# A change to a kernel

A Trainium2 kernel in Tile for eight cores. Each change is traced through the code before it is run; then its result is given, and at the end why.

## The inputs

From the reference program:

~~~python
D_MODEL = 1024
BATCH = 1
SEQ = 1024
DEPTH = 2
N_A_LAYERS = DEPTH // 2
N_B_LAYERS = DEPTH - N_A_LAYERS
EPS = 1e-6
A_HEADS = 8
A_DK = 128
A_DV = 256
A_QK_W = A_HEADS * A_DK
A_V_W = A_HEADS * A_DV
A_CONV_CH = 2 * A_QK_W + A_V_W
A_IN_W = A_CONV_CH + A_V_W + 2 * A_HEADS
CONV_W = 4
CHUNK = 64
B_Q_HEADS = 32
B_KV_HEADS = 4
B_GROUP = B_Q_HEADS // B_KV_HEADS
B_HD = 64
B_W = B_Q_HEADS * B_HD
B_KV_W = B_KV_HEADS * B_HD
WINDOW = 128
BLOCK = 128
N_BUCKETS = 32
MAX_DIST = 128
kernel_name = "yoco_gated_deltanet_swa_sink_hybrid"
_drawn_inputs = setup_float32
def setup_float32(seed: int = 0) -> dict:
    key = jax.random.key(0)
    ks = jax.random.split(key, 20)
    f = jnp.float32
    D = D_MODEL
    nA, nB = N_A_LAYERS, N_B_LAYERS
    def nrm(k, shape, scale):
        return jax.random.normal(k, shape, f) * scale
    dt = jnp.exp(jax.random.uniform(ks[5], (nA, A_HEADS), f, math.log(1e-3), math.log(1e-1)))
    return {
        "x": nrm(ks[0], (BATCH, SEQ, D), 1.0),
        "a_norm": 1.0 + nrm(ks[1], (nA, D), 0.02),
        "a_w_in": nrm(ks[2], (nA, D, A_IN_W), D ** -0.5),
        "a_conv": nrm(ks[3], (nA, CONV_W, A_CONV_CH), CONV_W ** -0.5),
        "a_A_log": jnp.log(jax.random.uniform(ks[4], (nA, A_HEADS), f, 1.0, 16.0)),
        "a_dt_bias": dt + jnp.log(-jnp.expm1(-dt)),
        "a_o_gain": 1.0 + nrm(ks[6], (nA, A_DV), 0.02),
        "a_w_out": nrm(ks[7], (nA, A_V_W, D), A_V_W ** -0.5),
        "kv_norm": 1.0 + nrm(ks[8], (D,), 0.02),
        "w_kv": nrm(ks[9], (D, 2 * B_KV_W), D ** -0.5),
        "k_gain": 1.0 + nrm(ks[10], (B_HD,), 0.02),
        "rel_bias": nrm(ks[11], (N_BUCKETS, B_Q_HEADS), 0.5),
        "b_norm": 1.0 + nrm(ks[12], (nB, D), 0.02),
        "b_w_in": nrm(ks[13], (nB, D, 2 * B_W), D ** -0.5),
        "b_q_gain": 1.0 + nrm(ks[14], (nB, B_HD), 0.02),
        "b_sinks": nrm(ks[15], (nB, B_Q_HEADS), 0.5),
        "b_w_out": nrm(ks[16], (nB, B_W, D), B_W ** -0.5),
    }
def setup_float32(seed=0):
    import zlib
    import numpy as np
    out = dict(_drawn_inputs(seed))
    spreads = {}
    factors = {'a_norm': 3.064,
     'a_o_gain': 5.371,
     'kv_norm': 8.0,
     'k_gain': 8.0,
     'b_norm': 8.0,
     'b_q_gain': 8.0,
     'b_sinks': 186.642}
    for name, (base, spread) in spreads.items():
        noise = np.random.default_rng([zlib.crc32(name.encode()), seed]).standard_normal(out[name].shape)
        drawn = base * np.exp(spread * noise) if base else spread * noise
        out[name] = __import__('jax').numpy.asarray(drawn.astype(out[name].dtype))
    for name, factor in factors.items():
        out[name] = (out[name] * factor).astype(out[name].dtype)
    return out
def setup_inputs():
    return {k: jnp.asarray(v).astype(jnp.bfloat16) for k, v in setup_float32(0).items()}
~~~

## The kernel

This version passes the check below.

~~~python
from contextlib import ExitStack
import numpy as np
import ml_dtypes
import concourse.bass as bass
from concourse import mybir
F32 = mybir.dt.float32
BF = mybir.dt.bfloat16
HF = mybir.dt.float16
I32 = mybir.dt.int32
AF = mybir.ActivationFunctionType
ALU = mybir.AluOpType
AX = mybir.AxisListType
NSYNC = mybir.DependencyInfo(mybir.DependencyClass.NoSync, mybir.DependencyReason.DATA)
EPS = 1e-6
NEG = -1e30
GRP = [list(range(8))]
def input_shard_spec():
    return {}
def _t5_bucket(dist):
    n = np.maximum(dist, 0)
    large = 16 + (np.log(np.maximum(n, 1) / 16) / np.log(128 / 16) * 16).astype(np.int64)
    large = np.minimum(large, 31)
    return np.where(n < 16, n, large).astype(np.int32)
def _consts():
    bf = ml_dtypes.bfloat16
    p = np.arange(128)
    ident = np.eye(128)
    low = (p[:, None] > p[None, :]).astype(np.float32)
    upi = (p[:, None] <= p[None, :]).astype(np.float32)
    masks = [ident, low, upi]
    for lv in range(7):
        b = 1 << lv
        same = (p[:, None] // (2 * b)) == (p[None, :] // (2 * b))
        m = same & ((p[:, None] // b) % 2 == 1) & ((p[None, :] // b) % 2 == 0)
        masks.append(m.astype(np.float32))
    cb = np.stack(masks, 1).reshape(128, -1).astype(np.float16)
    mA = np.where(p[None, :] < p[:, None], 0.0, 1e30)
    mP = np.where(p[None, :] >= p[:, None], 0.0, -1e30)
    cbb = np.concatenate([ident, ident[::-1], mA, mA, mP, mP], 1).astype(bf)
    cf = np.concatenate([upi, np.ones((128, 128))], 1).astype(np.float16)
    oh = np.zeros((32, 128))
    j = np.arange(128)
    oh[_t5_bucket(127 - j), j] = 1.0
    fl = np.zeros((8, 128), np.float32)
    fl[0] = NEG
    return cb, cbb, cf, oh.astype(bf), fl
def kernel(tc, ins, outs):
    nc = tc.nc
    V, S, G, T, SP = nc.vector, nc.scalar, nc.gpsimd, nc.tensor, nc.sync
    cb_np, cbb_np, cf_np, oh_np, fl_np = _consts()
    d_cb = nc.inline_tensor(cb_np, name="c_masks")
    d_cbb = nc.inline_tensor(cbb_np, name="c_perm")
    d_cf = nc.inline_tensor(cf_np, name="c_tri")
    d_oh = nc.inline_tensor(oh_np, name="c_onehot")
    d_fl = nc.inline_tensor(fl_np, name="c_flag")
    d_rt = nc.dram_tensor("rtab", [32, 384], BF, kind="Internal")
    def act_set(name):
        pre = S.preload_act_table_set(name)
        for i in group[0]:
            tc.add_manual_dep(pre.ins, i.ins.name, NSYNC, reason="table order")
        group[0] = []
        cur_set[0] = pre
        return pre
    cur_set = [None]
    def act(out, in_, func, **kw):
        i = S.activation(out, in_, func, **kw)
        if func in (AF.Copy, AF.Square):
            return i
        if cur_set[0] is not None:
            tc.add_manual_dep(i.ins, cur_set[0].ins.name, NSYNC, reason="table order")
        group[0].append(i)
        return i
    group = [[]]
    with tc.sbuf_pool(name="sb", bufs=1) as sb, ExitStack() as psA:
        pp = [psA.enter_context(tc.psum_pool(name="psA", bufs=1)), 2, 3]
        rot = [0]
        def ps(shape, dt=F32, s=None):
            if s is None:
                s = rot[0] % pp[1]
                rot[0] += 1
            return pp[0].tile(shape, dt, name=f"p{s}", tag=f"p{s}", bufs=pp[2])
        def psb(shape, dt=F32):
            return pp[0].tile(shape, dt, name="pbg", tag="pbg", bufs=2)
        KB = 1024
        regs = {"P": [0, 93.75 * KB], "X": [93.75 * KB, 117.75 * KB], "H": [117.75 * KB, 158.25 * KB], "L": [158.25 * KB, 207.75 * KB],
                "X2": [93.75 * KB, 117.75 * KB], "XB": [93.75 * KB, 117.75 * KB], "HB": [117.75 * KB, 158.25 * KB], "LB": [158.25 * KB, 207.75 * KB]}
        def st(shape, dt, name, reg="L", bufs=1, at=None):
            n = 1
            for d in shape[1:]:
                n *= d
            n *= 4 if dt == F32 else 2
            n = (n + 31) // 32 * 32
            if at is not None:
                return sb.tile(shape, dt, name=name, offset=at if isinstance(at, int) else offs[at][0])
            r = regs[reg]
            o = int(r[0])
            r[0] = o + n * bufs
            assert r[0] <= r[1], (name, reg, r)
            offs[name] = (o, n)
            if bufs > 1:
                return [sb.tile(shape, dt, name=f"{name}{b}", offset=o + b * n) for b in range(bufs)]
            return sb.tile(shape, dt, name=name, offset=o)
        offs = {}
        x_d = ins["x"][0, :, :].rearrange("(t p) d -> p t d", p=128)
        x = st([128, 8, 1024], BF, "x", "X")
        cb = st([128, 10, 128], HF, "cb", "P")
        cbb = st([128, 6, 128], BF, "cbb", "P")
        cf = st([128, 256], HF, "cf", "P")
        rows = st([16, 128], BF, "rows", "P")
        rowsN = st([8, 128], BF, "rowsN", "P")
        rows2 = st([20, 128], BF, "rows2", "P")
        d_cb3 = d_cb[:, :].rearrange("p (a b) -> p a b", a=10)
        d_cbb3 = d_cbb[:, :].rearrange("p (a b) -> p a b", a=6)
        G.dma_start(out=rowsN[:], in_=ins["a_norm"][0, :].rearrange("(k p) -> k p", p=128))
        pidG = G.partition_id()
        for ct, off in enumerate((pidG * 128, 1024 + pidG * 128, 2048 + pidG * 256, 2176 + pidG * 256)):
            G.dma_start(out=rows[4 * ct:4 * ct + 4, :], in_=ins["a_conv"][0, :, bass.ds(off, 128)])
        SP.dma_start(out=x[:, 0, :], in_=x_d[:, 0, :])
        SP.dma_start(out=cbb[:, 0, :], in_=d_cbb3[:, 0, :])
        SP.dma_start(out=cb[:, 0, :], in_=d_cb3[:, 0, :])
        for i in range(1, 4):
            SP.dma_start(out=x[:, i, :], in_=x_d[:, i, :])
        pid = SP.partition_id()
        wd = ins["a_w_in"][0, :, :].rearrange("(k p) c -> p k c", p=128)
        wA = st([128, 8, 512], HF, "wA", "H")
        wAs = st([128, 8, 512], BF, "wAs", at=int(regs["L"][0]))
        wZs = st([128, 8, 256], BF, "wZs", at=int(regs["L"][0]) + 8192)
        wZ = st([128, 8, 256], HF, "wZ", "H")
        wabs = st([128, 8, 2], BF, "wabs", "P")
        wab = st([128, 8, 2], HF, "wab", "P")
        SP.dma_start(out=wAs[:, :, 0:128], in_=wd[:, :, bass.ds(pid * 128, 128)])
        SP.dma_start(out=wAs[:, :, 128:256], in_=wd[:, :, bass.ds(1024 + pid * 128, 128)])
        SP.dma_start(out=wAs[:, :, 256:512], in_=wd[:, :, bass.ds(2048 + pid * 256, 256)])
        for i in range(4, 8):
            SP.dma_start(out=x[:, i, :], in_=x_d[:, i, :])
        SP.dma_start(out=wabs[:, :, 0:1], in_=wd[:, :, bass.ds(6144 + pid, 1)])
        SP.dma_start(out=wabs[:, :, 1:2], in_=wd[:, :, bass.ds(6152 + pid, 1)])
        hp = st([128, 2], BF, "hp", "P")
        SP.dma_start(out=hp[:, 0:1], in_=ins["a_A_log"][0:1, bass.ds(pid, 1)].to_broadcast([128, 1]))
        SP.dma_start(out=hp[:, 1:2], in_=ins["a_dt_bias"][0:1, bass.ds(pid, 1)].to_broadcast([128, 1]))
        SP.dma_start(out=cf[:], in_=d_cf[:, :])
        SP.dma_start(out=cbb[:, 1:6, :], in_=d_cbb3[:, 1:6, :])
        SP.dma_start(out=wZs[:], in_=wd[:, :, bass.ds(4096 + pid * 256, 256)])
        SP.dma_start(out=cb[:, 1:10, :], in_=d_cb3[:, 1:10, :])
        G.dma_start(out=rows2[0:8, :], in_=ins["kv_norm"][:].rearrange("(k p) -> k p", p=128))
        G.dma_start(out=rows2[8:16, :], in_=ins["b_norm"][0, :].rearrange("(k p) -> k p", p=128))
        G.dma_start(out=rows2[16:18, :], in_=ins["a_o_gain"][0, :].rearrange("(k p) -> k p", p=128))
        for j in range(2):
            G.dma_start(out=rows2[18:19, 64 * j:64 * j + 64], in_=ins["k_gain"][:].unsqueeze(0))
            G.dma_start(out=rows2[19:20, 64 * j:64 * j + 64], in_=ins["b_q_gain"][0:1, :])
        ident, mlow, mupi = cb[:, 0, :], cb[:, 1, :], cb[:, 2, :]
        snk = st([128, 32], BF, "snk", "P")
        SP.dma_start(out=snk[:], in_=ins["b_sinks"][0:1, :].to_broadcast([128, 32]))
        rb = st([32, 32], BF, "rb", "P")
        SP.dma_start(out=rb[:], in_=ins["rel_bias"][:, :])
        oh = st([32, 128], BF, "oh", "P")
        SP.dma_start(out=oh[:], in_=d_oh[:, :])
        flag = st([128, 1], F32, "flag", "P")
        SP.dma_start(out=flag[:], in_=d_fl[bass.ds(pid, 1), :].rearrange("a p -> p a"))
        xo = st([128, 1024], BF, "xo", "P")
        SP.dma_start(out=xo[:], in_=ins["x"][0, bass.ds(pid * 128, 128), :])
        wO = st([128, 16, 1024], BF, "wO", "P")
        wod = ins["a_w_out"][0, :, :].rearrange("(k p) c -> p k c", p=128)
        for i in range(4):
            SP.dma_start(out=wO[:, 4 * i:4 * i + 4, :], in_=wod[:, 4 * i:4 * i + 4, :])
        wKV = st([128, 8, 512], BF, "wKV", "P")
        SP.dma_start(out=wKV[:], in_=ins["w_kv"][:, :].rearrange("(k p) c -> p k c", p=128))
        wB = [st([128, 8, 512], BF, f"wB{n}", "P") for n in range(4, 8)] + [st([128, 8, 512], BF, "wB0", "P")]
        wB = wB[4:] + [None] * 3 + wB[:4]
        wbd = ins["b_w_in"][0, :, :].rearrange("(k p) c -> p k c", p=128)
        for i in (4, 5, 6, 7, 0):
            SP.dma_start(out=wB[i][:], in_=wbd[:, :, i * 512:(i + 1) * 512])
        eps = st([128, 4], F32, "eps", "P")
        V.memset(eps[:, 0:1], EPS)
        wz = st([128, 512], BF, "wz", "P")
        V.memset(wz[:], 0.0)
        wps = psb([128, 512])
        rT = st([128, 64], F32, "rT", "P")
        dg = st([128, 16, 128], HF, "dg", "H")
        def row_norm():
            pt = psb([128, 8], BF)
            T.transpose(pt[:], rowsN[:], cbb[0:8, 0, 0:8])
            V.tensor_copy(rT[:, 16:24], pt[:])
        def row_conv():
            pt = psb([128, 16], BF)
            after(T.transpose(pt[:], rows[:], cbb[0:16, 0, 0:16]), tl[3])
            V.tensor_copy(rT[:, 0:16], pt[:])
            for i in range(16):
                (V if i % 4 == 3 else G).tensor_scalar(out=dg[:, i, :], in0=ident, scalar1=rT[:, i:i + 1], scalar2=None, op0=ALU.mult)
        def foldZ():
            V.tensor_tensor(out=wab[:], in0=wabs[:], in1=rT[:, 16:24].unsqueeze(2).to_broadcast([128, 8, 2]), op=ALU.mult)
            for k in range(8):
                G.tensor_scalar(out=wZ[:, k, :], in0=wZs[:, k, :], scalar1=rT[:, 16 + k:17 + k], scalar2=None, op0=ALU.mult)
        kqP = st([128, 1], F32, "kqP", "P")
        def late_consts():
            pt = psb([128, 20], BF)
            T.transpose(pt[:], rows2[:], cbb[0:20, 0, 0:20])
            V.tensor_copy(rT[:, 24:44], pt[:])
            V.scalar_tensor_tensor(out=kqP[:], in0=rT[:, 42:43], scalar=0.125, in1=rT[:, 43:44], op0=ALU.mult, op1=ALU.mult)
            G.memset(rtab[:], NEG)
            pr = psb([32, 128])
            T.matmul(pr[:], lhsT=rb[:], rhs=oh[:], start=True, stop=True)
            V.tensor_copy(rtab[:, 128:256], pr[:])
            SP.dma_start(out=d_rt[:, :], in_=rtab[:])
            V.tensor_scalar(out=nsnk[:], in0=snk[:].rearrange("p (a e i) -> p a i e", a=2, e=2), scalar1=-1.0, scalar2=None, op0=ALU.mult)
        def foldB():
            for k in range(16):
                e = G if k % 4 == 3 else V
                after(e.tensor_scalar(out=wO[:, k, :].bitcast(HF), in0=wO[:, k, :], scalar1=rT[:, 40 + k % 2:41 + k % 2], scalar2=None, op0=ALU.mult), lastL[0] if e is G else lastU[0])
            for k in range(8):
                after(G.tensor_scalar(out=wKV[:, k, :].bitcast(HF), in0=wKV[:, k, :], scalar1=rT[:, 24 + k:25 + k], scalar2=None, op0=ALU.mult), lastL[0])
        lastL, lastU = [None], [None]
        act_set("natural_log_exp_and_others")
        rtab = st([32, 384], BF, "rtab_s", "P")
        nsnk = st([128, 2, 8, 2], F32, "nsnk", "P")
        def vrsqrt(out, in_, scale, n, nm_, e=EPS):
            t, i2, y = (st([128, n], F32, f"nw{nm_}{j}", "P") for j in range(3))
            V.tensor_scalar(out=t[:], in0=in_, scalar1=scale, scalar2=e, op0=ALU.mult, op1=ALU.add)
            V.tensor_scalar(out=y[:].bitcast(I32), in0=t[:].bitcast(I32), scalar1=1, scalar2=None, op0=ALU.logical_shift_right)
            V.tensor_scalar(out=y[:].bitcast(I32), in0=y[:].bitcast(I32), scalar1=-1.0, scalar2=1597463007.0, op0=ALU.mult, op1=ALU.add)
            for it in range(2):
                V.tensor_tensor(out=i2[:], in0=y[:], in1=y[:], op=ALU.mult)
                V.scalar_tensor_tensor(out=i2[:], in0=i2[:], scalar=-0.5, in1=t[:], op0=ALU.mult, op1=ALU.mult)
                V.scalar_tensor_tensor(out=out if it == 1 else y[:], in0=i2[:], scalar=1.5, in1=y[:], op0=ALU.add, op1=ALU.mult)
        hT = st([128, 8, 1024], BF, "hT", "H")
        ss = st([128, 8], F32, "ss", "P")
        rx = st([128, 8], F32, "rx", "P")
        rxh = st([128, 2, 8], BF, "rxh", "P")
        junk = st([128, 1024], HF, "junk", "X")
        junk2 = st([128, 1024], HF, "junk2", "X")
        rxB = st([128, 1024], F32, "rxB", "X")
        def warm(n):
            for i in range(n):
                T.matmul(wps[:], lhsT=wz[:, 0:128], rhs=wz[:], start=True, stop=True)
        def after(i, *js):
            for j in js:
                tc.add_manual_dep(i.ins, j.ins.name, NSYNC, reason="order")
            return i
        tl = [None] * 9
        def xT(t):
            for j in range(2):
                pt = ps([128, 4, 128], BF)
                for k in range(4):
                    tl[t] = T.transpose(pt[:, k, :], x[:, t, (4 * j + k) * 128:(4 * j + k + 1) * 128], cbb[:, 0, :])
                if j:
                    V.tensor_copy(hT[:, 4:8, t * 128:(t + 1) * 128], pt[:])
                else:
                    act(hT[:, 0:4, t * 128:(t + 1) * 128], pt[:], AF.Copy)
        def xsq(t):
            if t in (1, 3, 7):
                V.scalar_tensor_tensor(out=junk2[:], in0=x[:, t, :], scalar=1.0, in1=x[:, t, :], op0=ALU.mult, op1=ALU.mult, accum_out=ss[:, t:t + 1])
            else:
                act(junk[:], x[:, t, :], AF.Square, accum_out=ss[:, t:t + 1])
        def xnorm(h):
            sl = slice(4 * h, 4 * h + 4)
            act(rx[:, sl], ss[:, sl], AF.Ln, scale=1.0 / 1024, bias=eps[:, 0:1])
            act(rx[:, sl], rx[:, sl], AF.Exp, scale=-0.5)
            V.tensor_copy(rxh[:, 0, sl], rx[:, sl])
            V.tensor_tensor(out=rxh[:, 1, sl], in0=rx[:, sl], in1=rxh[:, 0, sl], op=ALU.subtract)
            p = ps([128, 512])
            for t in range(4):
                for i in range(2):
                    T.matmul(p[:, t * 128:(t + 1) * 128], lhsT=rxh[:, i, 4 * h + t:4 * h + t + 1].to_broadcast([128, 128]), rhs=cbb[:, 0, :], start=(i == 0), stop=(i == 1))
            act(rxB[:, 512 * h:512 * h + 512], p[:], AF.Copy)
        def foldA(c0, c1):
            for k in range(8):
                if k % 4 == 3:
                    act(wA[:, k, c0:c1], wAs[:, k, c0:c1], AF.Copy, scale=rT[:, 16 + k:17 + k])
                else:
                    V.tensor_scalar(out=wA[:, k, c0:c1], in0=wAs[:, k, c0:c1], scalar1=rT[:, 16 + k:17 + k], scalar2=None, op0=ALU.mult)
        pT = st([128, 4, 1027], HF, "pT", "H")
        V.memset(pT[:, :, 0:3], 0.0)
        og = st([128, 8, 256], HF, "og")
        wn = st([128, 8, 128], HF, "wn")
        dgL = st([128, 8, 128], HF, "dgL")
        Sb = st([128, 2, 256], HF, "Sb")
        Um = [st([128, 4, 128], HF, f"Um{q}") for q in range(2)]
        Tm = [st([128, 4, 128], HF, f"Tm{q}") for q in range(2)]
        Ym = [st([128, 4, 128], HF, f"Ym{q}") for q in range(2)]
        Lr = [st([128, 4, 128], HF, f"Lr{lv}") for lv in range(8)]
        Lc = [[Lr[lv] for lv in range(7)], [Lr[7]] + [st([128, 4, 128], HF, f"Lq{lv}", at=f"Lr{lv - 1}") for lv in range(1, 7)]]
        qkv = st([128, 8, 512], HF, "qkv")
        D = st([128, 8, 2, 128], HF, "D")
        junkS = st([128, 256], HF, "junkS")
        qh = st([128, 8, 2, 128], HF, "qh")
        pk = st([128, 8, 2, 128], HF, "pk")
        A = st([128, 8, 128], HF, "A")
        oT = st([128, 8, 2, 128], HF, "oT")
        zs = st([128, 8, 256], HF, "zs", "X2")
        qkT = st([128, 8, 2, 128], HF, "qkT", "X2")
        rv = st([128, 8, 384], HF, "rv", "X2")
        dgE = st([128, 8, 128], HF, "dgE", "X2")
        u = st([128, 8, 256], HF, "u", "X2")
        nq = st([128, 8, 256], HF, "nq", "X2")
        hpf = st([128, 2], F32, "hpf", "P")
        nA = st([128, 1], F32, "nA", "P")
        ab, beta, aa, mn, g, bg, so, ro = (st([128, 8] if n != "ab" else [128, 2, 8], F32, n, "P") for n in ("ab", "beta", "aa", "mn", "g", "bg", "so", "ro"))
        ghl = st([128, 2, 8], HF, "ghl", "P")
        Gc = st([128, 3, 8], F32, "Gc", "P")
        eG = st([128, 3, 8], F32, "eG", "P")
        sqk = st([128, 8, 2], F32, "sqk", "P")
        rqk = st([128, 8, 2], F32, "rqk", "P")
        def proj(h0, n):
            for ct in range(4):
                p = psb([128, n])
                for k in range(8):
                    m = T.matmul(p[:], lhsT=wA[:, k, ct * 128:(ct + 1) * 128], rhs=hT[:, k, h0:h0 + n], start=(k == 0), stop=(k == 7))
                    if k == 0 and h0 == 0 and ct >= 2:
                        after(m, tl[2 * ct + 1])
                    if k == 0 and h0 and ct == 0:
                        after(m, tl[8])
                V.tensor_tensor(out=pT[:, ct, 3 + h0:3 + h0 + n], in0=p[:], in1=rxB[:, h0:h0 + n], op=ALU.mult)
        def conv(q):
            for t in (2 * q, 2 * q + 1):
                p = ps([128, 512], F32, q // 2)
                for ct in range(4):
                    for tap in range(4):
                        T.matmul(p[:, ct * 128:(ct + 1) * 128], lhsT=pT[:, ct, t * 128 + tap:t * 128 + tap + 128], rhs=dg[:, ct * 4 + tap, :], start=(tap == 0), stop=(tap == 3))
                act(qkv[:, t, :], p[:], AF.Silu)
        def zproj(q):
            for t in (2 * q, 2 * q + 1):
                p = psb([128, 256])
                for k in range(8):
                    T.matmul(p[:], lhsT=hT[:, k, t * 128:(t + 1) * 128], rhs=wZ[:, k, :], start=(k == 0), stop=(k == 7))
                act(zs[:, t, :], p[:], AF.Silu, scale=rx[:, t:t + 1])
        def gates():
            V.tensor_copy(hpf[:], hp[:])
            act(nA[:], hpf[:, 0:1], AF.Exp)
            V.tensor_scalar(out=nA[:], in0=nA[:], scalar1=-1.0, scalar2=None, op0=ALU.mult)
            p = ps([128, 8, 2])
            for t in range(8):
                for k in range(8):
                    tl[8] = T.matmul(p[:, t, :], lhsT=hT[:, k, t * 128:(t + 1) * 128], rhs=wab[:, k, :], start=(k == 0), stop=(k == 7))
            V.tensor_tensor(out=ab[:], in0=p[:].rearrange("p t c -> p c t"), in1=rx[:].unsqueeze(1).to_broadcast([128, 2, 8]), op=ALU.mult)
            act(beta[:], ab[:, 0, :], AF.Exp, scale=-1.0)
            V.tensor_scalar(out=aa[:], in0=ab[:, 1, :], scalar1=hpf[:, 1:2], scalar2=None, op0=ALU.add)
            V.scalar_tensor_tensor(out=mn[:], in0=aa[:], scalar=-1.0, in1=aa[:], op0=ALU.mult, op1=ALU.min)
            act(mn[:], mn[:], AF.Exp)
            act(mn[:], mn[:], AF.Ln, bias=1.0)
            V.scalar_tensor_tensor(out=aa[:], in0=aa[:], scalar=0.0, in1=mn[:], op0=ALU.max, op1=ALU.add)
            V.tensor_scalar(out=g[:], in0=aa[:], scalar1=nA[:, 0:1], scalar2=None, op0=ALU.mult)
            V.tensor_copy(ghl[:, 0, :], g[:])
            V.tensor_tensor(out=ghl[:, 1, :], in0=g[:], in1=ghl[:, 0, :], op=ALU.subtract)
            V.tensor_scalar(out=beta[:], in0=beta[:], scalar1=1.0, scalar2=None, op0=ALU.add)
            V.reciprocal(beta[:], beta[:])
            pg = ps([128, 2, 8])
            for j in range(2):
                for i in range(2):
                    T.matmul(pg[:, j, :], lhsT=cf[:, j * 128:(j + 1) * 128], rhs=ghl[:, i, :], start=(i == 0), stop=(i == 1))
            V.tensor_copy(Gc[:, 0:2, :], pg[:])
            V.tensor_scalar(out=Gc[:, 2, :], in0=Gc[:, 0, :], scalar1=-1.0, scalar2=None, op0=ALU.mult)
            act(eG[:, 0:2, :], Gc[:, 0:2, :], AF.Exp)
            V.tensor_tensor(out=eG[:, 2, :], in0=Gc[:, 1, :], in1=Gc[:, 0, :], op=ALU.subtract)
            act(eG[:, 2, :], eG[:, 2, :], AF.Exp)
            V.tensor_tensor(out=bg[:], in0=beta[:], in1=eG[:, 0, :], op=ALU.mult)
            for t in range(8):
                G.tensor_scalar(out=dgE[:, t, :], in0=ident, scalar1=eG[:, 0, t:t + 1], scalar2=None, op0=ALU.mult)
                G.tensor_scalar(out=dgL[:, t, :], in0=ident, scalar1=eG[:, 1, t:t + 1], scalar2=None, op0=ALU.mult)
            for t in range(8):
                p = ps([128, 2, 128])
                T.matmul(p[:], lhsT=cbb[:, 0, :], rhs=cbb[:, 2:6:2, :], start=True, stop=False)
                for i in range(2):
                    T.matmul(p[:], lhsT=ghl[:, i, t:t + 1].to_broadcast([128, 128]), rhs=cf[:, 0:128].unsqueeze(1).to_broadcast([128, 2, 128]), start=False, stop=(i == 1))
                act(D[:, t, 0, :], p[:, 0, :], AF.Exp, scale=-1.0, bias=Gc[:, 0, t:t + 1])
                act(D[:, t, 1, :], p[:, 1, :], AF.Exp, bias=Gc[:, 2, t:t + 1])
        def prep(q):
            for t in (2 * q, 2 * q + 1):
                act(junkS[:, 0:128], qkv[:, t, 0:128], AF.Square, accum_out=sqk[:, t, 0:1])
                act(junkS[:, 128:256], qkv[:, t, 128:256], AF.Square, accum_out=sqk[:, t, 1:2])
            vrsqrt(rqk[:, 2 * q:2 * q + 2, :].rearrange("p a b -> p (a b)"), sqk[:, 2 * q:2 * q + 2, :].rearrange("p a b -> p (a b)"), 1.0, 4, f"k{q}")
            for t in (2 * q, 2 * q + 1):
                V.tensor_scalar(out=qh[:, t, 0, :], in0=qkv[:, t, 128:256], scalar1=rqk[:, t, 1:2], scalar2=None, op0=ALU.mult)
                V.tensor_scalar(out=qh[:, t, 1, :], in0=qkv[:, t, 0:128], scalar1=rqk[:, t, 0:1], scalar2=128 ** -0.5, op0=ALU.mult, op1=ALU.mult)
                pt = ps([128, 2, 128], HF, q // 2)
                T.transpose(pt[:, 0, :], qh[:, t, 0, :], ident)
                T.transpose(pt[:, 1, :], qh[:, t, 1, :], ident)
                act(qkT[:, t, :, :], pt[:], AF.Copy)
                p = ps([128, 2, 128], F32, q // 2)
                T.matmul(p[:].rearrange("p a b -> p (a b)"), lhsT=qkT[:, t, 0, :], rhs=qkT[:, t, :, :].rearrange("p a b -> p (a b)"), start=True, stop=True)
                V.scalar_tensor_tensor(out=A[:, t, :], in0=p[:, 0, :], scalar=beta[:, t:t + 1], in1=D[:, t, 0, :], op0=ALU.mult, op1=ALU.mult)
                V.tensor_tensor(out=pk[:, t, 0, :], in0=p[:, 1, :], in1=D[:, t, 1, :], op=ALU.mult)
        def mkL(h, lv, eng):
            lastL[0] = eng.tensor_tensor(out=Lc[h][lv][:], in0=A[:, 4 * h:4 * h + 4, :], in1=cb[:, 3 + lv, :].unsqueeze(1).to_broadcast([128, 4, 128]), op=ALU.mult)
        def tri(hs):
            for h in hs:
                mkL(h, 0, V)
                V.tensor_tensor(out=Tm[h][:], in0=ident.unsqueeze(1).to_broadcast([128, 4, 128]), in1=Lc[h][0][:], op=ALU.subtract)
                pt = ps([128, 4, 128], HF, h)
                for c in range(4):
                    T.transpose(pt[:, c, :], Tm[h][:, c, :], ident)
                V.tensor_copy(Um[h][:], pt[:])
                mkL(h, 1, V)
                for lv in range(2, 7):
                    mkL(h, lv, G)
            for lv in range(1, 7):
                for h in hs:
                    p = ps([128, 4, 128], F32, h)
                    for c in range(4):
                        T.matmul(p[:, c, :], lhsT=Lc[h][lv][:, c, :], rhs=Um[h][:, c, :], start=True, stop=True)
                    act(Ym[h][:], p[:], AF.Copy, scale=-1.0)
                for h in hs:
                    p = ps([128, 4, 128], F32, h)
                    for c in range(4):
                        T.matmul(p[:, c, :], lhsT=Tm[h][:, c, :], rhs=Ym[h][:, c, :], start=True, stop=True)
                    if lv < 6:
                        p2 = ps([128, 4, 128], F32, h)
                        for c in range(4):
                            T.matmul(p2[:, c, :], lhsT=Ym[h][:, c, :], rhs=Tm[h][:, c, :], start=True, stop=False)
                            T.matmul(p2[:, c, :], lhsT=ident, rhs=Tm[h][:, c, :], start=False, stop=True)
                    i = V.tensor_tensor(out=Um[h][:], in0=p[:], in1=Um[h][:], op=ALU.add)
                    if h == 0:
                        lastU[0] = i
                    if lv < 6:
                        act(Tm[h][:], p2[:], AF.Copy)
        def side(q):
            for t in (2 * q, 2 * q + 1):
                V.tensor_scalar(out=rv[:, t, 0:128], in0=qh[:, t, 0, :], scalar1=bg[:, t:t + 1], scalar2=None, op0=ALU.mult)
                G.tensor_scalar(out=rv[:, t, 128:384], in0=qkv[:, t, 256:512], scalar1=beta[:, t:t + 1], scalar2=None, op0=ALU.mult)
                V.tensor_scalar(out=pk[:, t, 1, :], in0=qh[:, t, 0, :], scalar1=eG[:, 2, t:t + 1], scalar2=None, op0=ALU.mult)
        def solve(q):
            for t in (2 * q, 2 * q + 1):
                p = ps([128, 128], F32, q // 2)
                T.matmul(p[:], lhsT=Um[q // 2][:, t % 4, :], rhs=rv[:, t, 0:128], start=True, stop=True)
                act(wn[:, t, :], p[:], AF.Copy, scale=-1.0)
                p = ps([128, 256], F32, q // 2)
                T.matmul(p[:], lhsT=Um[q // 2][:, t % 4, :], rhs=rv[:, t, 128:384], start=True, stop=True)
                if q < 2:
                    act(u[:, t, :], p[:], AF.Copy)
                else:
                    V.tensor_copy(u[:, t, :], p[:])
                p = ps([128, 256], F32, q // 2)
                T.matmul(p[:, 128:256], lhsT=wn[:, t, :], rhs=pk[:, t, 1, :], start=True, stop=False)
                T.matmul(p[:, 128:256], lhsT=ident, rhs=dgL[:, t, :], start=False, stop=True)
                T.matmul(p[:, 0:128], lhsT=wn[:, t, :], rhs=pk[:, t, 0, :], start=True, stop=False)
                T.matmul(p[:, 0:128], lhsT=qh[:, t, 1, :], rhs=dgE[:, t, :], start=False, stop=True)
                act(nq[:, t, :], p[:], AF.Copy)
        def scan(q):
            for t in (2 * q, 2 * q + 1):
                if t < 7:
                    p = ps([128, 256], F32, q // 2)
                    T.matmul(p[:], lhsT=pk[:, t, 1, :], rhs=u[:, t, :], start=True, stop=(t == 0))
                    n = (t + 1) % 2
                    if t > 0:
                        T.matmul(p[:], lhsT=nq[:, t, 128:256], rhs=Sb[:, t % 2, :], start=False, stop=True)
                    V.tensor_copy(Sb[:, n, :], p[:])
                po = ps([128, 256], F32, q // 2)
                T.matmul(po[:], lhsT=pk[:, t, 0, :], rhs=u[:, t, :], start=True, stop=(t == 0))
                if t > 0:
                    T.matmul(po[:], lhsT=nq[:, t, 0:128], rhs=Sb[:, t % 2, :], start=False, stop=True)
                act(junkS[:], po[:], AF.Square, accum_out=so[:, t:t + 1])
                if q < 2:
                    act(og[:, t, :], po[:], AF.Copy)
                else:
                    V.tensor_tensor(out=og[:, t, :], in0=po[:], in1=zs[:, t, :], op=ALU.mult)
        def opost(ts):
            for t in ts:
                if t < 4:
                    V.tensor_tensor(out=og[:, t, :], in0=og[:, t, :], in1=zs[:, t, :], op=ALU.mult)
            vrsqrt(ro[:, ts[0]:ts[-1] + 1], so[:, ts[0]:ts[-1] + 1], 1.0 / 256, len(ts), f"o{ts[0]}")
            for t in ts:
                V.tensor_scalar(out=dgE[:, t, :], in0=ident, scalar1=ro[:, t:t + 1], scalar2=None, op0=ALU.mult)
                pt = ps([128, 2, 128], F32, t // 4)
                for j in range(2):
                    T.matmul(pt[:, j, :], lhsT=og[:, t, j * 128:(j + 1) * 128], rhs=dgE[:, t, :], start=True, stop=True)
                if t % 2:
                    act(oT[:, t, :, :], pt[:], AF.Copy)
                else:
                    V.tensor_copy(oT[:, t, :, :], pt[:])
        warm(6)
        xT(0)
        row_norm()
        warm(1)
        xT(1)
        xsq(0)
        warm(1)
        xT(2)
        xsq(1)
        warm(1)
        xT(3)
        xsq(2)
        xsq(3)
        warm(4)
        foldA(0, 128)
        foldA(128, 256)
        row_conv()
        xnorm(0)
        foldA(256, 512)
        for t in range(4, 8):
            xT(t)
            xsq(t)
        xnorm(1)
        foldZ()
        gates()
        proj(0, 512)
        late_consts()
        act_set("silu_and_others")
        conv(0)
        conv(1)
        prep(0)
        prep(1)
        proj(512, 512)
        conv(2)
        conv(3)
        tri([0])
        side(0)
        side(1)
        prep(2)
        prep(3)
        tri([1])
        side(2)
        side(3)
        for q in range(2):
            solve(q)
            scan(q)
        for q in range(4):
            zproj(q)
        for q in range(2, 4):
            solve(q)
            scan(q)
        foldB()
        opost([0, 1, 2, 3])
        opost([4, 5, 6, 7])
        psA.close()
        psB = ExitStack()
        poolB = psB.enter_context(tc.psum_pool(name="psB", bufs=1))
        bufsB = {"s": 3, "t": 2, "o": 1, "w": 2}
        def pb(tag, shape, dt=F32):
            return poolB.tile(shape, dt, name=f"b{tag}", tag=f"b{tag}", bufs=bufsB[tag])
        for i, at in ((1, "wA"), (2, "pT")):
            wB[i] = st([128, 8, 512], BF, f"wB{i}", at=at)
            SP.dma_start(out=wB[i][:], in_=wbd[:, :, i * 512:(i + 1) * 512])
        xs2 = st([128, 1024], HF, "xs2", "LB")
        hK = st([128, 8, 128], HF, "hK", "LB")
        hB = st([128, 8, 128], HF, "hB", "LB")
        kvs = st([128, 512], HF, "kvs", "LB")
        kh = st([128, 4, 64], HF, "kh", "LB")
        ksq = st([128, 4, 64], F32, "ksq", "LB")
        qT = st([128, 16, 128], HF, "qT", "LB")
        qp = st([128, 16, 2, 64], HF, "qp", "LB")
        regs["LB"][0] = max(regs["LB"][0], offs["qkv"][0])
        oA = st([128, 8, 256], HF, "oA", "LB")
        kvA = st([128, 8, 512], HF, "kvA", "LB")
        with tc.collective(replica_groups=GRP, shared_outs=[oA[:]], sems=1) as cc:
            (r,) = cc.sems
            cc.remote_dma_broadcast_einops(oA[:], oT[:].rearrange("p a b c -> p a (b c)"), remote_sem=r, rearrange="R p S f -> S p R f")
            cc.wait_inc(r, 16, acquire=[oA[:]])
        bm = st([128, 32, 256], BF, "bm", at=offs["wA"][0] + 8192)
        wB[3] = st([128, 8, 512], BF, "wB3", at=offs["wA"][0] + 8192 + 16384)
        V.tensor_copy(wB[3][0:1, :, 0:1], oA[0:1, :, 0:1])
        V.tensor_copy(bm[0:1, 0:32:16, 0:1], oA[0:1, 0:2, 0:1])
        SP.dma_start(out=wB[3][:], in_=wbd[:, :, 3 * 512:4 * 512])
        for i in range(2):
            src = bass.AP(d_rt, i * 16 * 384, [[1, 128], [384, 16], [1, 256]])
            SP.dma_start(out=bm[:, 16 * i:16 * i + 16, :], in_=src)
        for i in range(2):
            G.tensor_scalar(out=bm[:, 16 * i:16 * i + 16, 0:128], in0=bm[:, 16 * i:16 * i + 16, 0:128], scalar1=flag[:, 0:1], scalar2=None, op0=ALU.add)
        wBO = [st([128, 8, 1024], BF, "wBOa", "XB"), st([128, 8, 1024], BF, "wBOb", at="wO")]
        wbod = ins["b_w_out"][0, :, :].rearrange("(k p) c -> p k c", p=128)
        s2 = st([128, 4], F32, "s2", "LB")
        sqj = st([128, 512], HF, "sqj", at="qT")
        for n in range(2):
            p = pb("w", [128, 512])
            for kt in range(16):
                T.matmul(p[:], lhsT=oA[:, kt // 2, (kt % 2) * 128:(kt % 2) * 128 + 128], rhs=wO[:, kt, n * 512:(n + 1) * 512].bitcast(HF), start=(kt == 0), stop=(kt == 15))
            hn = slice(n * 512, (n + 1) * 512)
            V.tensor_tensor(out=xs2[:, hn], in0=p[:], in1=xo[:, hn], op=ALU.add)
            pt = pb("t", [128, 4, 128], HF)
            for k in range(4):
                T.transpose(pt[:, k, :], xs2[:, n * 512 + k * 128:n * 512 + (k + 1) * 128], ident)
            act(sqj[:], xs2[:, hn], AF.Square, accum_out=s2[:, n:n + 1])
            V.tensor_copy(hK[:, 4 * n:4 * n + 4, :], pt[:])
            if n == 0:
                for k in range(4):
                    V.tensor_scalar(out=hB[:, k, :], in0=hK[:, k, :], scalar1=rT[:, 32 + k:33 + k], scalar2=None, op0=ALU.mult)
        V.tensor_tensor(out=s2[:, 2:3], in0=s2[:, 0:1], in1=s2[:, 1:2], op=ALU.add)
        e2 = st([128, 1], F32, "e2", "LB")
        V.tensor_scalar(out=e2[:], in0=s2[:, 2:3], scalar1=EPS / 1024, scalar2=EPS * EPS, op0=ALU.mult, op1=ALU.add)
        for k in range(4, 8):
            V.tensor_scalar(out=hB[:, k, :], in0=hK[:, k, :], scalar1=rT[:, 32 + k:33 + k], scalar2=None, op0=ALU.mult)
        vrsqrt(s2[:, 3:4], s2[:, 2:3], 1.0 / 1024, 1, "x2")
        zb = st([128, 2048], HF, "zb", "LB")
        qsq = [st([128, 512], F32, f"qsq{i}", at=offs["oA"][0] + 2048 * i) for i in range(2)]
        sq = st([128, 2, 32], F32, "sq", "LB")
        y = [st([128, 512], BF, f"y{n}", "LB") for n in range(2)]
        ob = [st([128, 2, 4, 64], HF, f"ob{i}", "LB") for i in range(4)]
        oBT = st([128, 16, 128], HF, "oBT", at="qp")
        sk = st([128, 8], F32, "sk", "LB")
        kz = st([128, 2, 2, 2, 128], HF, "kz", "LB")
        vv = st([128, 2, 256], HF, "vv", "LB")
        zlast = [None]
        def zchunk(n):
            p = pb("w", [128, 512])
            for k in range(8):
                zlast[0] = T.matmul(p[:], lhsT=hB[:, k, :], rhs=wB[4 + n][:, k, :], start=(k == 0), stop=(k == 7))
            act(zb[:, n * 512:(n + 1) * 512], p[:], AF.Silu, scale=s2[:, 3:4])
        def qmm(n):
            p = pb("s", [128, 512])
            for k in range(8):
                qlast[0] = T.matmul(p[:], lhsT=hB[:, k, :], rhs=wB[n][:, k, :], start=(k == 0), stop=(k == 7))
            act(qsq[n % 2][:], p[:], AF.Square)
            return p
        qlast = [None]
        def qnorm(a, pq):
            for e in range(2):
                n = 2 * a + e
                V.reduce_sum(out=sq[:, 0, 8 * n:8 * n + 8], in_=qsq[e][:].rearrange("p (a b) -> p a b", a=8), axis=AX.X)
            vrsqrt(sq[:, 1, 16 * a:16 * a + 16], sq[:, 0, 16 * a:16 * a + 16], 1.0 / 64, 16, f"q{a}", e2[:, 0:1])
            for e in range(2):
                n = 2 * a + e
                V.tensor_tensor(out=qp[:, 8 * a:8 * a + 8, e, :], in0=pq[e][:].rearrange("p (a b) -> p a b", a=8), in1=sq[:, 1, 8 * n:8 * n + 8].unsqueeze(2).to_broadcast([128, 8, 64]), op=ALU.mult)
        def qtr(a):
            for j in range(2):
                pt = pb("t", [128, 4, 128], HF)
                for i in range(4):
                    tq = after(T.transpose(pt[:, i, :], qp[:, 8 * a + 4 * j + i, :, :].rearrange("p a b -> p (a b)"), ident), zlast[0])
                V.tensor_copy(qT[:, 8 * a + 4 * j:8 * a + 4 * j + 4, :], pt[:])
            return tq
        p = pb("s", [128, 512])
        for k in range(8):
            T.matmul(p[:], lhsT=hK[:, k, :], rhs=wKV[:, k, :].bitcast(HF), start=(k == 0), stop=(k == 7))
        act(ksq[:].rearrange("p a b -> p (a b)"), p[:, 0:256], AF.Square)
        act(kvs[:, 256:512], p[:, 256:512], AF.Copy, scale=s2[:, 3:4])
        V.reduce_sum(out=sk[:, 0:4], in_=ksq[:], axis=AX.X)
        vrsqrt(sk[:, 4:8], sk[:, 0:4], 1.0 / 64, 4, "kn", e2[:, 0:1])
        V.tensor_tensor(out=kh[:], in0=p[:, 0:256].rearrange("p (a b) -> p a b", a=4), in1=sk[:, 4:8].unsqueeze(2).to_broadcast([128, 4, 64]), op=ALU.mult)
        pq = [qmm(0), qmm(1)]
        pt = pb("t", [128, 2, 128], HF)
        for a in range(2):
            after(T.transpose(pt[:, a, :], kh[:, 2 * a:2 * a + 2, :].rearrange("p a b -> p (a b)"), ident), qlast[0])
        V.tensor_scalar(out=kvs[:, 0:256], in0=pt[:].rearrange("p a b -> p (a b)"), scalar1=kqP[:, 0:1], scalar2=None, op0=ALU.mult)
        with tc.collective(replica_groups=GRP, shared_outs=[kvA[:]], sems=1) as cc:
            (r,) = cc.sems
            cc.remote_dma_broadcast_einops(kvA[:], kvs[:], remote_sem=r, repeat="R p f -> S p R f")
            cc.wait_inc(r, 16, acquire=[kvA[:]])
        prv = (pidG + 7) % 8
        G.memset(kz[:], 0.0)
        for hi in range(2):
            sl = slice(64 * hi, 64 * hi + 64)
            G.tensor_copy(kz[sl, :, hi, 1, :], kvs[sl, 0:256].rearrange("p (a b) -> p a b", a=2))
        G.tensor_copy(vv[:, 1, :], kvs[:, 256:512])
        for hi in range(2):
            sl = slice(64 * hi, 64 * hi + 64)
            G.tensor_copy(kz[sl, :, hi, 0, :], kvA[sl, bass.ds(prv, 1), 0:256].rearrange("p o (a b) -> p (o a) b", a=2))
        G.tensor_copy(vv[:, 0, :], kvA[:, bass.ds(prv, 1), 256:512].rearrange("p a b -> p (a b)"))
        for i in range(2):
            G.tensor_copy(wBO[i][0:1, :, 0:1], kvA[0:1, :, 0:1])
        for i in range(4):
            SP.dma_start(out=wBO[i // 2][:, 4 * (i % 2):4 * (i % 2) + 4, :], in_=wbod[:, 4 * i:4 * i + 4, :])
        qnorm(0, pq)
        pq = [qmm(2), qmm(3)]
        zchunk(0)
        qnorm(1, pq)
        zchunk(1)
        qtr(0)
        zchunk(2)
        zchunk(3)
        tq1 = qtr(1)
        nm = st([128, 16, 2], F32, "nm", "LB")
        sm = st([128, 16, 2], F32, "sm", "LB")
        es = st([128, 2, 8, 2], F32, "es", "LB")
        oF = [st([128, 2, 4, 64], HF, f"oF{i}", at=offs["kvA"][0] + 1024 * i) for i in range(2)]
        o_P = int(regs["XB"][0])
        last = {}
        def seq(eng, i):
            if last.get(eng) is not None:
                after(i, last[eng])
            last[eng] = i
            return i
        last["pe"] = tq1
        groups = [(0, 0, 4), (0, 4, 4), (1, 0, 2), (1, 2, 2), (1, 4, 2), (1, 6, 2)]
        NG = len(groups)
        gend = [8 * a + i0 + n - 1 for a, i0, n in groups]
        sc, PTs, pts, pos = {}, {}, {}, {}
        def S_(k):
            a, i = k // 8, k % 8
            sc[k] = p = pb("s", [128, 2, 256])
            pf = p[:].rearrange("p a b -> p (a b)")
            seq("pe", T.matmul(pf, lhsT=cbb[:, 1, :], rhs=bm[:, 16 * a + i:16 * a + i + 9:8, :], start=True, stop=False))
            seq("pe", T.matmul(pf, lhsT=qT[:, k, :], rhs=kz[:, a, :, :, :].rearrange("p a b c -> p (a b c)"), start=False, stop=True))
        def M_(k):
            seq("dv", V.tensor_reduce(out=nm[:, k, :], in_=sc[k][:], axis=AX.X, op=ALU.max, negate=True))
        def N_(k):
            seq("dv", V.tensor_tensor(out=nm[:, k, :], in0=nm[:, k, :], in1=nsnk[:, k // 8, k % 8, :], op=ALU.min))
        def E_(k):
            PTs[k] = (st([128, 2, 256], HF, f"P{k}", at=o_P + 1024 * (k % 4)), st([128, 4, 128], HF, f"PT{k}", at=o_P + 4096 + 1024 * (k % 4)))
            for e in range(2):
                seq("ac", act(PTs[k][0][:, e, :], sc[k][:, e, :], AF.Exp, bias=nm[:, k, e:e + 1], accum_out=sm[:, k, e:e + 1]))
        def TP_(k):
            pts[k] = pb("t", [128, 4, 128], HF)
            for j in range(4):
                seq("pe", T.transpose(pts[k][:, j, :], PTs[k][0][:, j // 2, (j % 2) * 128:(j % 2) * 128 + 128], ident))
        def C_(k):
            if k % 4 == 1:
                seq("ac", act(PTs[k][1][:], pts[k][:], AF.Copy))
            else:
                seq("dv", V.tensor_copy(PTs[k][1][:], pts[k][:]))
        def PV_(k):
            g = [x for x in range(NG) if gend[x] >= k][0]
            a, i0, n = groups[g]
            i4 = k - 8 * a - i0
            if i4 == 0:
                pos[g] = pb("o" if g < 5 else "s", [128, 2, n, 64])
            for e in range(2):
                for j in range(2):
                    seq("pe", T.matmul(pos[g][:, e, i4, :], lhsT=PTs[k][1][:, 2 * e + j, :], rhs=vv[:, j, (2 * a + e) * 64:(2 * a + e + 1) * 64], start=(j == 0), stop=(j == 1)))
        def gsl(g):
            a, i0, n = groups[g]
            return a, n, slice(8 * a + i0, 8 * a + i0 + n), slice(i0, i0 + n)
        def F1(g):
            a, n, sl, isl = gsl(g)
            seq("dv", V.tensor_tensor(out=es[:, a, isl, :], in0=nm[:, sl, :], in1=nsnk[:, a, isl, :], op=ALU.subtract))
            seq("ac", act(es[:, a, isl, :], es[:, a, isl, :], AF.Exp))
        def F2(g):
            a, n, sl, isl = gsl(g)
            seq("dv", V.tensor_tensor(out=es[:, a, isl, :], in0=es[:, a, isl, :], in1=sm[:, sl, :], op=ALU.add))
        def F3(g):
            a, n, sl, isl = gsl(g)
            seq("dv", V.reciprocal(es[:, a, isl, :], es[:, a, isl, :]))
        def F4(g):
            a, n, sl, isl = gsl(g)
            oFg = oF[g % 2][:, :, 0:n, :]
            seq("dv", V.tensor_tensor(out=oFg, in0=pos[g][:], in1=es[:, a, isl, :].rearrange("p i e -> p e i").unsqueeze(3).to_broadcast([128, 2, n, 64]), op=ALU.mult))
            kw = dict(out=ob[g % 4][:, :, 0:n, :], in0=oFg, in1=zb[:, 1024 * a:1024 * a + 1024].rearrange("p (e i d) -> p e i d", e=2, i=8)[:, :, isl, :], op=ALU.mult)
            if g >= 4:
                seq("dv", V.tensor_tensor(**kw))
            else:
                G.tensor_tensor(**kw)
        def F5(g):
            a, n, sl, isl = gsl(g)
            i0 = isl.start
            pt = pb("t", [128, 2, n // 2, 128], HF)
            for e in range(2):
                for j in range(n // 2):
                    seq("pe", T.transpose(pt[:, e, j, :], ob[g % 4][:, e, 2 * j:2 * j + 2, :].rearrange("p a b -> p (a b)"), ident))
            oBg = oBT[:, 8 * a:8 * a + 8, :].rearrange("p (e j) q -> p e j q", e=2)[:, :, i0 // 2:(i0 + n) // 2]
            if g >= 4:
                seq("dv", V.tensor_copy(oBg, pt[:]))
            else:
                seq("ac", act(oBg, pt[:], AF.Copy))
            for n_ in range(2):
                for e in range(2):
                    for j in range(n // 2):
                        todo.append((n_, 8 * a + 4 * e + i0 // 2 + j))
        todo, pys, cnt = [], [None, None], [0, 0]
        def W_(c):
            for i in range(min(c, len(todo))):
                n_, kt = todo.pop(0)
                if pys[n_] is None:
                    pys[n_] = pb("w", [128, 512])
                seq("pe", T.matmul(pys[n_][:], lhsT=oBT[:, kt, :], rhs=wBO[kt // 8][:, kt % 8, n_ * 512:(n_ + 1) * 512], start=(cnt[n_] == 0), stop=(cnt[n_] == 15)))
                cnt[n_] += 1
        act_set("natural_log_exp_and_others")
        for k in range(-3, 19):
            if k + 3 < 16:
                S_(k + 3)
            if 0 <= k + 2 < 16:
                M_(k + 2)
            if 0 <= k + 1 < 16:
                E_(k + 1)
            for g in range(NG):
                if k == gend[g] + 3 and g < 5 or k == 17 and g == 5:
                    F4(g)
            if 0 <= k + 2 < 16:
                N_(k + 2)
            for g in range(NG):
                if k == gend[g]:
                    F1(g)
                if k == gend[g] + 1:
                    F2(g)
            if 0 <= k < 16:
                TP_(k)
                C_(k)
            if 0 <= k - 2 < 14:
                PV_(k - 2)
            if k in (15, 16):
                PV_(k - 1)
            W_(3 if k < 16 else 99)
            for g in range(NG):
                if k == gend[g] + (5 if g < 4 else 3) and g < 5 or k == 17 and g == 5:
                    F5(g)
                if k == gend[g] + 1:
                    F3(g)
        todo.sort()
        ya = [st([128, 8, 512], BF, f"ya{n}", at=f"wB{4 + n}") for n in range(2)]
        with tc.collective(replica_groups=GRP, shared_outs=[ya[0][:], ya[1][:]], sems=2) as cc:
            for n in range(2):
                while cnt[n] < 16:
                    W_(1)
                V.tensor_tensor(out=y[n][:], in0=pys[n][:], in1=xs2[:, n * 512:(n + 1) * 512], op=ALU.add)
                cc.remote_dma_broadcast_einops(ya[n][:], y[n][:], remote_sem=cc.sems[n], repeat="R p f -> S p R f")
            for n in range(2):
                cc.wait_inc(cc.sems[n], 16, acquire=[ya[n][:]])
        o_d = outs[0][0, :, :].rearrange("(r p) f -> p r f", p=128)
        for n in range(2):
            SP.dma_start(out=o_d[:, :, n * 512:(n + 1) * 512], in_=ya[n][:])
        psB.close()
~~~

## The check

Each version is built for the chip and then run in the instruction-level simulator with its race detector on. The run must end, and the outputs must be finite and agree with the reference within bounds. A version can fail by a data race, a semaphore race, a deadlock, NaN or inf, wrong values, a read of memory that it has not written, or a refusal by the build. The simulator fills memory that was never written with NaN and refuses most reads of bytes that still belong to an earlier tile. Tile gives a tile its slot at its first write; tiles of one tag take their slots in the order in which the code first writes them, while other ready work may be reordered; a deadlock over slots is found when the kernel is built. The race detector takes semaphore waits and drains, with what follows from them, as order. Queue order serves between TensorE's matmuls and transposes, except in the row-tile case below; on another engine it does not order a compute instruction's write after an earlier compute instruction's read, whatever the distance. It also counts as data races, when nothing orders them, two engines on one PSUM bank and 32-partition quadrant, reads included; two matmuls from different row tiles of one tiling mode into one bank and quadrant; and two Pool instructions in which different Q7 cores both read or both write the same 16 partitions, the cores being counted from each operand's start partition. A wait on an engine's compute instruction covers its earlier compute instructions. Most reads of SBUF or PSUM bytes last written under another tensor's name are refused, padding included.

## Change 1, to the kernel above

~~~diff
--- before.py
+++ after.py
@@ -2,6 +2,8 @@
 import numpy as np
 import ml_dtypes
 import concourse.bass as bass
+from concourse.libnrt import PhysicalAddress, logical_to_physical_core_id
+from concourse.replica_groups import get_dma_mask_from_physical
 from concourse import mybir
 F32 = mybir.dt.float32
 BF = mybir.dt.bfloat16
@@ -787,10 +789,22 @@
                 while cnt[n] < 16:
                     W_(1)
                 V.tensor_tensor(out=y[n][:], in0=pys[n][:], in1=xs2[:, n * 512:(n + 1) * 512], op=ALU.add)
-                cc.remote_dma_broadcast_einops(ya[n][:], y[n][:], remote_sem=cc.sems[n], repeat="R p f -> S p R f")
-            for n in range(2):
-                cc.wait_inc(cc.sems[n], 16, acquire=[ya[n][:]])
+            eng = [mybir.EngineType.Pool]
+            for arm in tc.SwitchCoreId(eng):
+                me = arm.logical % 8
+                phys = [logical_to_physical_core_id(arm.logical - me + r, arm.node_id_4) for r in range(8)]
+                if me == 0:
+                    cc.wait_entry_barrier(synchronizes=[ya[0][:], ya[1][:]])
+                    total = sum(bin(get_dma_mask_from_physical(phys[r], phys[0])).count("1") for r in range(1, 8))
+                    for n in range(2):
+                        cc.wait_inc(cc.sems[n], total, acquire=[ya[n][:]])
+                else:
+                    to = PhysicalAddress.from_phys(phys[0], node_id=arm.node_id_4)
+                    for n in range(2):
+                        cc.remote_dma(ya[n][:, me, :], y[n][:], remote_sem=cc.sems[n], pid=to.pnc, routing_id=to.rid, dma_engine_mask=get_dma_mask_from_physical(phys[me], phys[0]))
         o_d = outs[0][0, :, :].rearrange("(r p) f -> p r f", p=128)
         for n in range(2):
-            SP.dma_start(out=o_d[:, :, n * 512:(n + 1) * 512], in_=ya[n][:])
+            cols = slice(n * 512, (n + 1) * 512)
+            SP.dma_start(out=o_d[:, 0, cols], in_=y[n][:])
+            SP.dma_start(out=o_d[:, 1:8, cols], in_=ya[n][:, 1:8, :])
         psB.close()
~~~

### Trace

1. The diff, in order.
 - Imports: `PhysicalAddress`, `logical_to_physical_core_id`, `get_dma_mask_from_physical`. No memory is touched.
 - Inside the last collective: the `remote_dma_broadcast_einops` from `y[n]` to `ya[n]` goes, and so does the `wait_inc(cc.sems[n], 16, acquire=[ya[n][:]])` that every core ran. In their place stands a switch on the core id, on Pool. Core 0 has an entry barrier and two waits for `total`. Cores 1 to 7 have two `remote_dma` calls each, from `y[n]` into `ya[n][:, me, :]` of core 0.
 - Output: one store per n becomes two. Row block 0 comes from `y[n]`, blocks 1 to 7 from `ya[n][:, 1:8, :]`. Both are issued by SP on every core.

2. Shapes and indices. `y[n]` is [128, 512] BF, and `ya[n][:, me, :]` is [128, 512] BF, so 1 KiB per partition goes to offset me * 1024. For me = 1 that is bytes 1024 to 2047, for me = 4 bytes 4096 to 5119, for me = 7 bytes 7168 to 8191. `ya[n]` is 8 * 512 * 2 = 8192 B and lies at `wB4` or `wB5`, each also 8192 B. Store blocks `o_d[:, 0, cols]` and `o_d[:, 1:8, cols]` have shapes [128, 512] and [128, 7, 512], which match their sources. On core 0, block 0 of the sequence is its own 128 rows, because `xo` is loaded from `pid * 128`. The index mapping is right there.

3. The senders' source. Does `remote_dma` read `y[n]` before VectorE has written it? `V.tensor_tensor(out=y[n][:], ...)` precedes it in the trace and the same tile is named, so the dependency tracker adds a wait. The new SP store of `y[n]` only reads, beside another read. This closes.

4. Semaphore count. The broadcast had 16 arrivals per semaphore from eight ranks. Now seven ranks send, and `total` sums the set bits of `get_dma_mask_from_physical(phys[r], phys[0])` for r = 1 to 7. Sender `me` passes the same mask function with `phys[me], phys[0]`, so the expected number and the posted one come from the same expression, if each masked engine posts one increment. The Trainium skill says, on DMA bandwidth and descriptors, that each participating engine's last descriptor is a strongly ordered +1 after that engine's data. Whether the remote call adds a filler is not printed. Two semaphores serve two values of n, and each wait is for the full sum, so no partial set can meet it. The printed lines show no fault.

5. Can a sender write core 0's `ya` while core 0 still reads `wB4`? Core 0's last use of `wB[4]` and `wB[5]` is in `zchunk(0)` and `zchunk(1)`, long before. `cc.wait_entry_barrier(synchronizes=[ya[0][:], ya[1][:]])` names both destinations on the receiving side, where no remote send would otherwise take part in the entry handshake. How the handshake is generated for the senders is left out. No fault is shown.

6. Core 0's stores. `ya[n][:, 1:8, :]` is filled by seven senders, and the SP store follows `wait_inc(..., acquire=[ya[n][:]])`. Block 0 of `ya` stays unwritten there, and nothing reads it: the store of that block takes `y[n]`. Core 0 closes.

7. Cores 1 to 7 at the stores. Who writes `ya[n][:, 1:8, :]` on core 3, say? The stores stand outside the switch, so core 3 runs `SP.dma_start(out=o_d[:, 1:8, cols], in_=ya[n][:, 1:8, :])`.
 - Core 3's arm is the `else`: its two `remote_dma` calls address `to = PhysicalAddress.from_phys(phys[0], ...)`, so the bytes land in core 0's SBUF.
 - Every other sender likewise targets `phys[0]`. No line sends to core 3.
 - No local instruction writes `ya`. Its only other mentions are `acquire` and `synchronizes`, which run on core 0 and carry no data.
 - The last writer of those addresses on core 3 is `SP.dma_start(out=wB[i][:], in_=wbd[...])` for i = 4 and 5, under the names `wB4` and `wB5`.

8. Is that read harmless because it is finite weight data? By the check, most reads of SBUF or PSUM bytes last written under another tensor's name are refused. For n = 0 the store reads bytes 1024 to 8191 of the `wB4` range on 128 partitions, all of them last written as `wB4`. Before the change the broadcast filled all eight blocks on each core and every core waited for 16. Both the data and the wait are gone for seven cores. If the read were let through, the outputs of cores 1 to 7 would carry projection weights in blocks 1 to 7, and their block 0 would hold that core's own rows instead of rows 0 to 127.

9. Remaining place: the Pool switch near its neighbours. It runs after the gating `G.tensor_tensor` calls of groups 0 to 3, adds no operand in PSUM and allocates no tile. Nothing there is met earlier than step 7.

10. Forecast. The stale read on cores 1 to 7 happens on every schedule, since no write to `ya` exists there. The open points in steps 4 and 5 depend on lines left out and rank below it. Wrong outputs on those cores would follow only if the simulator let the read through. The expected first failure is a refused read of `ya` bytes that still belong to `wB4`. The one way to a pass would be that reads and outputs on cores other than 0 go unjudged, which no printed line states.

Verdict before the run: it reads memory that it has not written, or goes out of bounds (chance of passing: 14 in 100).

### Result

The version read memory that it had not written, or went out of bounds.

~~~text
concourse.bass_interp.WorkerFailure: Worker process crashed during simulation: 5 (exit code 1), 6 (exit code 1)
Worker 5 raised RuntimeError: Attempt to read data for sbuf tensor ya0_2333 (id: 199) accessed memory that's potentially conflicting with
- wB4_168 (line 104, id: 27)
(The other workers' errors are in this exception's `raised`, and on stderr.)
~~~

## Trying a fix

Steps 7 and 8 found this fault: worker 5 takes the sending arm, nothing fills its `ya0_2333`, and its SP store meets bytes of `wB4_168` (line 104, id 27). The stores need core 0's condition; the receiving arm supplies it together with the declared counts.

~~~diff
--- before.py
+++ after.py
@@ -790,4 +790,5 @@
                     W_(1)
                 V.tensor_tensor(out=y[n][:], in0=pys[n][:], in1=xs2[:, n * 512:(n + 1) * 512], op=ALU.add)
+            o_d = outs[0][0, :, :].rearrange("(r p) f -> p r f", p=128)
             eng = [mybir.EngineType.Pool]
             for arm in tc.SwitchCoreId(eng):
@@ -799,12 +800,11 @@
                     for n in range(2):
                         cc.wait_inc(cc.sems[n], total, acquire=[ya[n][:]])
+                    for n in range(2):
+                        cols = slice(n * 512, (n + 1) * 512)
+                        G.dma_start(out=o_d[:, 0, cols], in_=y[n][:])
+                        G.dma_start(out=o_d[:, 1:8, cols], in_=ya[n][:, 1:8, :])
                 else:
                     to = PhysicalAddress.from_phys(phys[0], node_id=arm.node_id_4)
                     for n in range(2):
                         cc.remote_dma(ya[n][:, me, :], y[n][:], remote_sem=cc.sems[n], pid=to.pnc, routing_id=to.rid, dma_engine_mask=get_dma_mask_from_physical(phys[me], phys[0]))
-        o_d = outs[0][0, :, :].rearrange("(r p) f -> p r f", p=128)
-        for n in range(2):
-            cols = slice(n * 512, (n + 1) * 512)
-            SP.dma_start(out=o_d[:, 0, cols], in_=y[n][:])
-            SP.dma_start(out=o_d[:, 1:8, cols], in_=ya[n][:, 1:8, :])
         psB.close()
~~~

Only core 0 now reads `ya`, and a dependent inside its arm waits for that arm's count, so blocks 1 to 7 have landed. Pool issues the stores because the switch covers Pool alone. Cores 1 to 7 leave their output unwritten; if the check judges every core, NaN or wrong values follow. The entry handshake and the mask counts are smaller risks. Chance of passing: 66 in 100.

The patched version passed the check.

The run confirms that reading `ya` on core 0 alone ends the refusal, and that the entry handshake and `total` serve the reads in the arm; it was not run on a chip. The patch cures the fault and keeps the gather. It gives up SP as issuer of the stores. Cores 1 to 7 now store no output, so the pass suggests, without proving, that theirs is not compared. No further store of `ya` is printed.

## Why change 1 failed

The deciding rule is the check's: most reads of SBUF or PSUM bytes last written under another tensor's name are refused, this store's among them, whatever later becomes of the value.

Before the change the broadcast filled all eight blocks of `ya[n]` on every core, and the count that each core's `wait_inc` declared with `acquire=[ya[n][:]]` held the store until they had landed.

By the code, a chip would store old weights on cores 1 to 7, while core 0's output does not depend on them. If the outputs of cores 1 to 7 are not compared, only the checker objects; not run on a chip.

The trace in hindsight. Step 7 decided it and step 8 named the refusal; the recount of bytes 1024 to 8191 holds.

Step 8 is false in "Both the data and the wait are gone for seven cores": the data are gone, but the store follows the join, which pads the other arms, so its wait there stands and is met.

Step 7 is false in "Its only other mentions are `acquire` and `synchronizes`": `shared_outs=[ya[0][:], ya[1][:]]` is another, seen by every core.

Steps 4 and 5 rested on lines left out, the posting of increments and the handshake. The failure does not settle them; the patched version keeps both and passes in the simulator. Step 10's doubt is settled in part: reads on other cores are checked, while their outputs, which the patched version leaves unwritten, are likely not compared.

To carry over. When a broadcast becomes a gather to one core, check every later read of the destination that still runs on the senders: find who writes those bytes on that core, under that tensor's name.
